# Cross-attention output projection: last eight columns computed in two token halves, with their split weights held on chip and the final norm and store done per half

A Trainium2 kernel in Tile, reviewed for correctness before it was run.

## The reference

~~~python
import jax, jax.numpy as jnp
from jax import lax
import numpy as np
D_MODEL = 4096
BATCH = 1
SEQ = 256
DEPTH = 1
CHUNK = 64
N_LEFT_CHUNKS = 8
BAND = N_LEFT_CHUNKS + 1
A_WIDTH = D_MODEL // 2
A_HEAD_DIM = 128
A_HEADS = A_WIDTH // A_HEAD_DIM
REL_MAX = 128
REL_SIZE = REL_MAX + CHUNK
B_WIDTH = D_MODEL - A_WIDTH
POOL_WINDOWS = (2, 4, 8, 16)
B_GROUPS = len(POOL_WINDOWS)
B_GROUP_DIM = B_WIDTH // B_GROUPS
MIX_WIDTH = A_WIDTH + B_WIDTH
IN_COLS = 4 * A_WIDTH + 2 * B_WIDTH
XA_HEADS = 4
XA_HEAD_DIM = D_MODEL // 16
XA_WIDTH = XA_HEADS * XA_HEAD_DIM
N_MEM = 256
EPS = 1e-6
NEG_INF = -1e30
kernel_name = "hybrid_chunked_attn_multiscale_pool_block"
def rmsnorm(x, g):
    xf = x.astype(jnp.float32)
    y = xf * lax.rsqrt(jnp.mean(xf * xf, axis=-1, keepdims=True) + EPS)
    return (y * g.astype(jnp.float32)).astype(x.dtype)
def chunked_rel_attention(q, k, v, rel_bias):
    b, s, h, dh = q.shape
    nc = s // CHUNK
    qc = (q * (dh ** -0.5)).reshape(b, nc, CHUNK, h, dh)
    pad = ((0, 0), (N_LEFT_CHUNKS * CHUNK, 0), (0, 0), (0, 0))
    kp = jnp.pad(k, pad).reshape(b, nc + N_LEFT_CHUNKS, CHUNK, h, dh)
    vp = jnp.pad(v, pad).reshape(b, nc + N_LEFT_CHUNKS, CHUNK, h, dh)
    band_idx = jnp.arange(nc)[:, None] + jnp.arange(BAND)[None, :]
    kb = kp[:, band_idx].reshape(b, nc, BAND * CHUNK, h, dh)
    vb = vp[:, band_idx].reshape(b, nc, BAND * CHUNK, h, dh)
    scores = jnp.einsum('bcqhd,bckhd->bchqk', qc, kb).astype(jnp.float32)
    qi = jnp.arange(CHUNK)[:, None]
    kj = jnp.arange(BAND * CHUNK)[None, :]
    dist = qi + N_LEFT_CHUNKS * CHUNK - kj
    rel_idx = jnp.clip(dist, -(CHUNK - 1), REL_MAX) + (CHUNK - 1)
    bias = rel_bias[:, rel_idx].astype(jnp.float32)
    key_chunk = jnp.arange(nc)[:, None] + jnp.repeat(jnp.arange(BAND), CHUNK)[None, :] - N_LEFT_CHUNKS
    valid = (key_chunk >= 0)[None, :, None, None, :]
    scores = jnp.where(valid, scores + bias[None, None], NEG_INF)
    probs = jax.nn.softmax(scores, axis=-1).astype(v.dtype)
    out = jnp.einsum('bchqk,bckhd->bcqhd', probs, vb)
    return out.reshape(b, s, h * dh)
def multiscale_pool(u, w_pool, pool_scale):
    b, s, c = u.shape
    uf = u.astype(jnp.float32)
    cs = jnp.pad(jnp.cumsum(uf, axis=1), ((0, 0), (1, 0), (0, 0)))
    t = jnp.arange(s)
    groups = []
    for gi, w in enumerate(POOL_WINDOWS):
        lo, hi = gi * B_GROUP_DIM, (gi + 1) * B_GROUP_DIM
        start = jnp.maximum(t + 1 - w, 0)
        count = (t + 1 - start).astype(jnp.float32)
        mean = (cs[:, 1:, lo:hi] - cs[:, start, lo:hi]) / count[None, :, None]
        groups.append(mean - uf[:, :, lo:hi])
    d = jnp.stack(groups, axis=2).astype(u.dtype)
    y = jnp.einsum('bsgi,gio->bsgo', d, w_pool).reshape(b, s, c)
    return y * pool_scale
def mixer_sublayer(x, g_pre, w_in, rel_bias, w_pool, pool_scale, w_out, g_post):
    b, s, _ = x.shape
    h = rmsnorm(x, g_pre)
    proj = h @ w_in
    q, k, v, gate_a, u_b, gate_b = jnp.split(
        proj, [A_WIDTH, 2 * A_WIDTH, 3 * A_WIDTH, 4 * A_WIDTH, 4 * A_WIDTH + B_WIDTH], axis=-1)
    shp = (b, s, A_HEADS, A_HEAD_DIM)
    att = chunked_rel_attention(q.reshape(shp), k.reshape(shp), v.reshape(shp), rel_bias)
    y_a = att * jax.nn.silu(gate_a)
    y_b = multiscale_pool(u_b, w_pool, pool_scale) * jax.nn.silu(gate_b)
    y = jnp.concatenate([y_a, y_b], axis=-1) @ w_out
    return x + rmsnorm(y, g_post)
def memory_xattn_sublayer(x, m, g_pre, w_xq, w_xk, w_xv, w_xo, g_post):
    b, s, _ = x.shape
    h = rmsnorm(x, g_pre)
    q = (h @ w_xq).reshape(b, s, XA_HEADS, XA_HEAD_DIM) * (XA_HEAD_DIM ** -0.5)
    k = (m @ w_xk).reshape(b, m.shape[1], XA_HEADS, XA_HEAD_DIM)
    v = (m @ w_xv).reshape(b, m.shape[1], XA_HEADS, XA_HEAD_DIM)
    scores = jnp.einsum('bshd,bmhd->bhsm', q, k).astype(jnp.float32)
    probs = jax.nn.softmax(scores, axis=-1).astype(v.dtype)
    out = jnp.einsum('bhsm,bmhd->bshd', probs, v).reshape(b, s, XA_WIDTH)
    return x + rmsnorm(out @ w_xo, g_post)
def setup_inputs(seed: int = 0) -> dict:
    key = jax.random.key(seed)
    ks = jax.random.split(key, 18)
    f32 = jnp.float32
    def nrm(k, shape, scale):
        return jax.random.normal(k, shape, f32) * scale
    def gain(k, shape):
        return 1.0 + 0.05 * jax.random.normal(k, shape, f32)
    return {
        "x": nrm(ks[0], (BATCH, SEQ, D_MODEL), 1.0),
        "mem": nrm(ks[1], (BATCH, N_MEM, D_MODEL), 1.0),
        "g_mix_pre": gain(ks[2], (DEPTH, D_MODEL)),
        "w_in": nrm(ks[3], (DEPTH, D_MODEL, IN_COLS), D_MODEL ** -0.5),
        "rel_bias": nrm(ks[4], (DEPTH, A_HEADS, REL_SIZE), 0.5),
        "w_pool": nrm(ks[5], (DEPTH, B_GROUPS, B_GROUP_DIM, B_GROUP_DIM), B_GROUP_DIM ** -0.5),
        "pool_scale": gain(ks[6], (DEPTH, B_WIDTH)),
        "w_out": nrm(ks[7], (DEPTH, MIX_WIDTH, D_MODEL), MIX_WIDTH ** -0.5),
        "g_mix_post": gain(ks[8], (DEPTH, D_MODEL)),
        "g_xa_pre": gain(ks[9], (DEPTH, D_MODEL)),
        "g_mem": gain(ks[10], (DEPTH, D_MODEL)),
        "w_xq": nrm(ks[11], (DEPTH, D_MODEL, XA_WIDTH), D_MODEL ** -0.5),
        "w_xk": nrm(ks[12], (DEPTH, D_MODEL, XA_WIDTH), D_MODEL ** -0.5),
        "w_xv": nrm(ks[13], (DEPTH, D_MODEL, XA_WIDTH), D_MODEL ** -0.5),
        "w_xo": nrm(ks[14], (DEPTH, XA_WIDTH, D_MODEL), XA_WIDTH ** -0.5),
        "g_xa_post": gain(ks[15], (DEPTH, D_MODEL)),
    }
def reference(x, mem, g_mix_pre, w_in, rel_bias, w_pool, pool_scale, w_out, g_mix_post,
              g_xa_pre, g_mem, w_xq, w_xk, w_xv, w_xo, g_xa_post):
    for layer in range(DEPTH):
        x = mixer_sublayer(x, g_mix_pre[layer], w_in[layer], rel_bias[layer], w_pool[layer],
                           pool_scale[layer], w_out[layer], g_mix_post[layer])
        m = rmsnorm(mem, g_mem[layer])
        x = memory_xattn_sublayer(x, m, g_xa_pre[layer], w_xq[layer], w_xk[layer], w_xv[layer],
                                  w_xo[layer], g_xa_post[layer])
    return x
_drawn_inputs = setup_inputs
def setup_inputs(seed=0):
    import zlib
    import numpy as np
    out = dict(_drawn_inputs(seed))
    spreads = {}
    factors = {}
    for name, (base, spread) in spreads.items():
        noise = np.random.default_rng([zlib.crc32(name.encode()), seed]).standard_normal(out[name].shape)
        drawn = base * np.exp(spread * noise) if base else spread * noise
        out[name] = __import__('jax').numpy.asarray(drawn.astype(out[name].dtype))
    for name, factor in factors.items():
        out[name] = (out[name] * factor).astype(out[name].dtype)
    return out
~~~

## The kernel before

This version passed the check below.

~~~python
from contextlib import ExitStack
import numpy as np
import concourse.bass as bass
import concourse.tile as tile
from concourse import mybir
from concourse._compat import with_exitstack
from concourse.masks import make_identity
F32 = mybir.dt.float32
F32R = mybir.dt.float32r
AF = mybir.ActivationFunctionType
OP = mybir.AluOpType
AX = mybir.AxisListType
P = 128
S = 256
D = 4096
KT = D // P
NH = 16
HD = 128
XH = 4
XHD = 256
CHUNK = 64
REL_MAX = 128
EPS = 1e-6
SUB = 1024
WINDOWS = (2, 4, 8, 16)
NEG_INF = -1e30
G_MIX_PRE, G_MIX_POST, G_XA_PRE, G_MEM, G_XA_POST = 0, 32, 64, 96, 128
POOL_SCALE = 160
INV_COUNT = 176
NVEC = INV_COUNT + 4 * 16
XV_REST = 24
XO_HEAD = 6
OUT_HEAD = 4
def stream_order():
    def cols(kind, c):
        return [[(kind, c, 8 * s + i) for i in range(8)] for s in range(KT // 8)]
    def strip(kind, g, k):
        return [(kind, g, k), (kind, g, k + 1)]
    def pool(g):
        return [[("pool", g, c + j, i) for j in range(2) for i in range(4)] for c in (0, 2)]
    subs = []
    for hg in range(4):
        subs += [strip("v", hg, k) for k in range(0, KT, 2)]
        for h in range(4 * hg, 4 * hg + 4):
            for c in (h, 16 + h, 48 + h):
                subs += cols("in", c)
    xv = [strip("xv", 0, k) for k in range(0, KT, 2)]
    for g in range(4):
        for j, c in enumerate([64 + 4 * g + j for j in range(4)] + [80 + 4 * g + j for j in range(4)]):
            subs += cols("in", c)
            if j % 2 if g else j == 7:
                subs.append(xv.pop(0))
        if g < 3:
            subs += pool(g)
    subs += xv
    for k in (0, 4):
        for c in range(0, OUT_HEAD, 2):
            subs += [[("out", c + j, k + i) for j in range(2) for i in range(4)]]
    for k in range(8, KT, 8):
        if k == 16:
            subs += pool(3)
        subs += [[("out", c, k + i) for i in range(8)] for c in range(OUT_HEAD)]
    for c in range(OUT_HEAD, KT):
        subs += cols("out", c)
    for k in range(0, KT, 2):
        subs += [[("xk", k)], [("xk", k + 1)]]
        if k < XV_REST:
            subs += [strip("xv", 1, k)]
    for c in range(8):
        subs += cols("xq", c)
    subs += [strip("xv", 1, k) for k in range(XV_REST, KT, 2)]
    for k in (0, 4):
        for c in range(0, XO_HEAD, 2):
            subs += [[("xo", c + j, k + i) for j in range(2) for i in range(4)]]
    for c in range(XO_HEAD, KT):
        subs += [[("xo", c, i) for i in range(8)]]
    return subs
@with_exitstack
def block_kernel(ctx: ExitStack, tc: tile.TileContext, x, mem, ws, relb, vecs, out):
    nc = tc.nc
    subs = stream_order()
    n = len(subs)
    LA = 3
    WB = LA + 1
    RAWB = 4
    XB = 3
    MB = 6
    const = ctx.enter_context(tc.tile_pool(name="const", bufs=1))
    big = ctx.enter_context(tc.tile_pool(name="big", bufs=1))
    wpool = ctx.enter_context(tc.tile_pool(name="wpool", bufs=1))
    xin = ctx.enter_context(tc.tile_pool(name="xin", bufs=XB))
    com = ctx.enter_context(tc.tile_pool(name="com", bufs=1))
    psum = ctx.enter_context(tc.tile_pool(name="psum", bufs=1, space=bass.MemoryType.PSUM))
    ctx.enter_context(tc.manual_schedule())
    free_banks = [f"b{j}" for j in range(8)]
    owner = {}
    def bank(name):
        tag = free_banks.pop(0)
        t = psum.tile([P, 512], F32, tag=tag, name=name)
        owner[id(t)] = (tag, t)
        return t
    def done(t):
        free_banks.append(owner.pop(id(t))[0])
    def buf(tag, shape, name, dtype=F32, bufs=1):
        return com.tile(shape, dtype, tag=tag, name=name, bufs=bufs)
    tasks, firsts = {}, {}
    def at(i, f, *a):
        tasks.setdefault(i, []).append((f, a))
    def first_at(i, f, *a):
        firsts.setdefault(i, []).append((f, a))
    def halves(name):
        t = [big.tile([P, 16, 512], F32R, tag=f"A{j}", name=f"{name}{j}") for j in range(2)]
        def part(kt, k=1):
            return t[kt // 16][:, kt % 16:kt % 16 + k, :]
        return part
    def pairs(ap):
        return ap.rearrange("p (a b) -> p a b", b=S)
    raws, Hs, Ls = {}, {}, {}
    def load_sub(s, cuts=1):
        if s < n:
            raws[s] = wpool.tile([P, SUB], F32, tag="raw", name="raw", bufs=RAWB)
            w = SUB // cuts
            for j in range(cuts):
                nc.sync.dma_start(raws[s][:, j * w:j * w + w], ws[s][:, j * w:j * w + w])
    def split_sub(s, cuts=1):
        if s >= n:
            return
        r = raws.pop(s)
        h = wpool.tile([P, SUB], F32R, tag="wh", name="wh", bufs=WB)
        l = wpool.tile([P, SUB], F32R, tag="wl", name="wl", bufs=WB)
        w = SUB // cuts
        for j in range(cuts):
            c = slice(j * w, j * w + w)
            nc.scalar.copy(h[:, c], r[:, c])
            nc.vector.tensor_sub(l[:, c], r[:, c], h[:, c].bitcast(F32))
        Hs[s], Ls[s] = h, l
    def load_x(src, c, store, tag, eng=None):
        store[c] = xin.tile([P, 2, S], F32, tag=tag, name=tag, bufs=XB)
        (eng or nc.sync).dma_start(store[c], src[c])
    def split_act(dst, src, g):
        nc.scalar.activation(dst[:, :S], src, AF.Copy, scale=g)
        nc.vector.scalar_tensor_tensor(dst[:, S:], src, g, dst[:, :S].bitcast(F32), op0=OP.mult, op1=OP.subtract)
    class Rms:
        def __init__(self, name):
            self.name = name
            self.acc = None
        def square(self, src):
            if self.acc is None:
                self.acc = buf("acc", [P, 2, S], f"acc_{self.name}")
                nc.scalar.activation(self.acc, src, AF.Square)
                self.sq = None
            else:
                self.sq = buf("sq", [P, 2, S], "sq", bufs=2)[:, :src.shape[1], :]
                nc.scalar.activation(self.sq, src, AF.Square)
        def add(self):
            if self.sq is not None:
                nc.vector.tensor_add(self.acc, self.acc, self.sq)
                self.sq = None
        def sums(self, src=None, first=True, last=True):
            if first:
                self.p = bank("ms")
            src = self.acc if src is None else src
            for t in range(2):
                for j in range(src.shape[1]):
                    nc.tensor.matmul(self.p[:, t:t + 1], src[:, j, t * P:(t + 1) * P], ones[:, 0:1],
                                     start=first and t + j == 0, stop=last and j == src.shape[1] - 1,
                                     skip_group_check=True)
        def root(self):
            v = const.tile([P, 2], F32, name=f"v_{self.name}")
            nc.vector.tensor_scalar(v, self.p[:, 0:2], 1.0 / D, EPS, op0=OP.mult, op1=OP.add)
            done(self.p)
            self.r = const.tile([P, 2], F32, name=f"r_{self.name}")
            nc.gpsimd.tensor_tensor(out=self.r, in0=v, in1=half, op=OP.pow)
            self.dg = buf("dg", [P, 2, P], "dg")
            nc.vector.tensor_mul(self.dg, ident[:, None, :].to_broadcast([P, 2, P]),
                                 self.r[:, :, None].to_broadcast([P, 2, P]))
        def spread(self):
            self.q = bank("mr")
            nc.tensor.matmul(self.q[:, :S], ones, self.dg.rearrange("p a b -> p (a b)"), start=True, stop=True)
        def keep(self):
            self.R = buf("R", [P, S], f"R_{self.name}", bufs=2)
            nc.scalar.copy(self.R, self.q[:, :S])
            done(self.q)
        def all_at(self, i):
            at(i, self.sums)
            first_at(i + 1, self.root)
            at(i + 2, self.spread)
            first_at(i + 3, self.keep)
    def mm_cols(acc, H, L, kk, X, first, last):
        w = slice(kk * P, kk * P + P)
        nc.tensor.matmul(acc, H[:, w], X, start=first, stop=last, skip_group_check=True)
        nc.tensor.matmul(acc[:, :S], L[:, w], X[:, :S], start=False, stop=last, skip_group_check=True)
    def mm_strip(accs, H, L, kk, X, first, last):
        w = slice(kk * 512, kk * 512 + 512)
        for t in range(2):
            xh = X[:, t * P:(t + 1) * P]
            xl = X[:, S + t * P:S + (t + 1) * P]
            nc.tensor.matmul(accs[t], xh, H[:, w], start=first, stop=False)
            nc.tensor.matmul(accs[t], xl, H[:, w], start=False, stop=False)
            nc.tensor.matmul(accs[t], xh, L[:, w], start=False, stop=last)
    def mm_xk(accs, H, L, X, first, last):
        for j in range(8):
            o = accs[j // 2][:, (j % 2) * S:(j % 2) * S + S]
            w = slice(j * P, j * P + P)
            nc.tensor.matmul(o, H[:, w], X[:, :S], start=first and j % 2 == 0, stop=False, skip_group_check=True)
            nc.tensor.matmul(o, H[:, w], X[:, S:], start=False, stop=False, skip_group_check=True)
            nc.tensor.matmul(o, L[:, w], X[:, :S], start=False, stop=last, skip_group_check=True)
    def gather(acc, dst):
        t = buf("t1", [P, S], "t1", bufs=2)
        nc.scalar.copy(t, acc[:, S:])
        nc.vector.tensor_add(dst, acc[:, :S], t)
        done(acc)
    accs = {}
    where = {}
    for i, s in enumerate(subs):
        for t in s:
            where.setdefault(t[:-1], {})[t[-1]] = i
    def begin(*key):
        return min(where[key].values())
    def end(*key):
        return max(where[key].values())
    xch = {}
    rx = Rms("x")
    def x_prep(c):
        for j in range(2):
            kt = 2 * c + j
            split_act(xHL(kt)[:, 0, :], xch[c][:, j, :], gv[:, G_MIX_PRE + kt:G_MIX_PRE + kt + 1])
    def x_stat(c):
        rx.square(xch.pop(c))
        rx.add()
    rx.all_at(KT // 2 - LA + 2)
    hd = {}
    def split_copy(h, l, src):
        nc.scalar.copy(h, src)
        nc.vector.tensor_sub(l, src, h.bitcast(F32))
    def head_v(hg):
        a = accs.pop(("v", hg))
        hd["v", hg] = v = buf("v", [P, 2, 512], "v")
        for t in range(2):
            nc.scalar.activation(v[:, t, :], a[t], AF.Copy, scale=rx.r[:, t:t + 1])
            done(a[t])
    def head_v_split(hg):
        hd["vs", hg] = [buf(tag, [P, 512], "vhl", dtype=F32R) for tag in ("m4", "xt")]
        split_copy(*hd["vs", hg], hd["v", hg][:, 0, :])
    def scaled(key, dst, R):
        s = buf("t2", [P, S], "t2")
        gather(accs.pop(key), s)
        nc.vector.tensor_mul(dst, s, R.R)
    def head_qk(h, j):
        if j == 0:
            hd["qk", h] = buf("m0", [P, 2, S], "qk")
        scaled(("in", 16 * j + h), hd["qk", h][:, j, :], rx)
    def head_bias(h):
        hd["b", h] = buf("m1", [P, 512], "rb")[:, :384]
        nc.sync.dma_start(hd["b", h], relb[h])
    def head_qk_split(h):
        if "hl" not in hd:
            hd["hl"] = buf("d", [P, 4, 512], "ahl", dtype=F32R)
        d, qk = hd["hl"], hd["qk", h]
        split_copy(d[:, 0, :S], d[:, 0, S:], qk[:, 1, :])
        split_copy(d[:, 1, :P], d[:, 1, P:S], qk[:, 0, P:])
    def mm3(o, w, wl, x, xl, start, stop):
        nc.tensor.matmul(o, w, x, start=start, stop=False, skip_group_check=True)
        nc.tensor.matmul(o, w, xl, start=False, stop=False, skip_group_check=True)
        nc.tensor.matmul(o, wl, x, start=False, stop=stop, skip_group_check=True)
    def head_scores(h):
        p, d = bank("sc"), hd["hl"]
        qk = hd.pop(("qk", h))
        nc.tensor.matmul(p[:, 0:P], qk[:, 0, 0:P], qk[:, 1, 0:P], start=True, stop=False, skip_group_check=True)
        mm3(p[:, P:384], d[:, 1, :P], d[:, 1, P:S], d[:, 0, :S], d[:, 0, S:], False, True)
        hd["s", h] = p
    parts = (slice(0, P), slice(P, 384))
    def head_max(h):
        e, p = buf("m2", [P, 512], "pr")[:, :384], hd.pop(("s", h))
        nc.vector.scalar_tensor_tensor(e, p[:, :384], HD ** -0.5, hd.pop(("b", h)), op0=OP.mult, op1=OP.add)
        done(p)
        st = buf("st", [P, 8], "st", bufs=2)
        for t, c in enumerate(parts):
            nc.vector.reduce_max(st[:, t:t + 1], e[:, c], axis=AX.X)
        nc.vector.tensor_scalar(st[:, 2:4], st[:, 0:2], -1.0, None, op0=OP.mult)
        hd["p", h] = e, st
    def head_exp(h):
        e, st = hd["p", h]
        for t, c in enumerate(parts):
            nc.scalar.activation(e[:, c], e[:, c], AF.Exp, bias=st[:, 2 + t:3 + t], accum_out=st[:, 4 + t:5 + t])
    def head_soft(h):
        e, st = hd.pop(("p", h))
        nc.vector.reciprocal(st[:, 6:8], st[:, 4:6])
        for t, c in enumerate(parts):
            nc.vector.tensor_scalar(e[:, c], e[:, c], st[:, 6 + t:7 + t], None, op0=OP.mult)
        hd["p", h] = e
    def head_turn(h):
        p, e = bank("pt"), hd.pop(("p", h))
        for j in range(3):
            nc.tensor.transpose(p[:, j * P:(j + 1) * P], e[:, j * P:(j + 1) * P], ident)
        hd["pt", h] = p
    def head_turned(h):
        t, p, d = buf("m3", [P, 512], "ptc")[:, :P], hd.pop(("pt", h)), hd["hl"]
        split_copy(d[:, 2, :S], d[:, 2, S:], p[:, :S])
        nc.scalar.copy(t, p[:, S:384])
        done(p)
        hd["pt", h] = t
    def head_att(h):
        p, v, t, d = bank("at"), hd["v", h // 4], hd.pop(("pt", h)), hd["hl"]
        vs = hd["vs", h // 4]
        c = slice((h % 4) * P, (h % 4) * P + P)
        mm3(p[:, :S], vs[0][:, c], vs[1][:, c], d[:, 2, :S], d[:, 2, S:], True, False)
        nc.tensor.matmul(p[:, P:S], v[:, 1, c], t, start=False, stop=True, skip_group_check=True)
        hd["at", h] = p
    ge = {}
    def silu_in(key):
        ge[key] = buf("ge", [P, 2, S], "ge")
        scaled(key, ge[key][:, 0, :], rx)
    def silu_exp(key):
        t = ge[key]
        nc.scalar.activation(t[:, 1, :], t[:, 0, :], AF.Exp, scale=-1.0)
    def silu(key, dst, scale=None):
        t = ge.pop(key)
        g, e = t[:, 0, :], t[:, 1, :]
        nc.vector.tensor_scalar(e, e, 1.0, None, op0=OP.add)
        nc.vector.reciprocal(e, e)
        if scale is None:
            nc.vector.tensor_mul(dst, g, e)
        else:
            nc.vector.scalar_tensor_tensor(dst, g, scale, e, op0=OP.mult, op1=OP.mult)
    def head_gate(h):
        hd["g", h] = buf("m5", [P, 512], "sg")[:, :S]
        silu(("in", 48 + h), hd["g", h])
    def head_y(h):
        p = hd.pop(("at", h))
        nc.vector.tensor_mul(yT["y"][:, h, :], p[:, :S], hd.pop(("g", h)))
        done(p)
    for hg in range(4):
        at(end("v", hg) + 1, head_v, hg)
        at(end("v", hg) + 4, head_v_split, hg)
    for h in range(NH):
        eq, ek, eg = (end("in", c) for c in (h, 16 + h, 48 + h))
        at(eq + 1, head_bias, h)
        at(eq + 1, head_qk, h, 0)
        at(ek + 1, head_qk, h, 1)
        at(ek + 2, head_qk_split, h)
        at(ek + 4, head_scores, h)
        at(ek + 5, head_max, h)
        at(eg + 1, silu_in, ("in", 48 + h))
        at(ek + 6, head_exp, h)
        at(eg + 2, silu_exp, ("in", 48 + h))
        at(ek + 7, head_soft, h)
        at(eg + 4, head_gate, h)
        at(ek + 9, head_turn, h)
        at(ek + 10, head_turned, h)
        at(ek + 12, head_att, h)
        at(ek + 13, head_y, h)
    pg = {}
    def pool_u(g, c):
        if "uw" not in pg:
            pg["uw"] = buf("uw", [P, 8, S + 16], "uw")
            nc.vector.memset(pg["uw"][:, :, 0:16], 0.0)
        scaled(("in", 64 + 4 * g + c), pg["uw"][:, c, 16:], rx)
    def pool_sum(g, b, j):
        step, o = 1 << j, 4 + 2 * (1 - j % 2)
        src = pg["uw"][:, o:o + 2, :] if j else pg["uw"][:, 2 * b:2 * b + 2, :]
        o = 4 + 2 * (j % 2)
        nc.vector.tensor_add(pg["uw"][:, o:o + 2, 16:], src[:, :, 16:], src[:, :, 16 - step:S + 16 - step])
    def pool_d(g, b):
        if b == 0:
            pg["d", g] = buf("d", [P, 4, 512], "d", dtype=F32R)
        u = pg["uw"][:, 2 * b:2 * b + 2, :]
        o = 4 + 2 * (g % 2)
        w = pg["uw"][:, o:o + 2, :]
        f = buf("f", [P, 2, 16], "f")
        ic = gv[:, INV_COUNT + 16 * g:INV_COUNT + 16 * g + 16][:, None, :].to_broadcast([P, 2, 16])
        nc.vector.tensor_mul(f, w[:, :, 16:32], ic)
        d = w[:, :, 16:]
        nc.vector.scalar_tensor_tensor(d, d, 1.0 / WINDOWS[g], u[:, :, 16:], op0=OP.mult, op1=OP.subtract)
        nc.vector.tensor_sub(d[:, :, 0:16], f, u[:, :, 16:32])
    def pool_split(g, b):
        o = 4 + 2 * (g % 2)
        d = pg["uw"][:, o:o + 2, 16:]
        hl = pg["d", g][:, 2 * b:2 * b + 2, :]
        nc.scalar.copy(hl[:, :, :S], d)
        nc.vector.tensor_sub(hl[:, :, S:], d, hl[:, :, :S].bitcast(F32))
    def pool_gate(g, c):
        if c == 0:
            pg["g", g] = buf("v", [P, 4, S], "pg")
        k = POOL_SCALE + 4 * g + c
        silu(("in", 80 + 4 * g + c), pg["g", g][:, c, :], gv[:, k:k + 1])
    def pool_y(g, c):
        s = buf("t2", [P, S], "t2")
        gather(accs.pop(("pool", g, c)), s)
        nc.vector.tensor_mul(yT["y"][:, 16 + 4 * g + c, :], s, pg["g", g][:, c, :])
    for g in range(4):
        for c in range(4):
            at(end("in", 64 + 4 * g + c) + 1, pool_u, g, c)
            at(end("in", 80 + 4 * g + c) + 1, silu_in, ("in", 80 + 4 * g + c))
            at(end("in", 80 + 4 * g + c) + 2, silu_exp, ("in", 80 + 4 * g + c))
            at(end("in", 80 + 4 * g + c) + (10 if g == 3 and c == 3 else 3), pool_gate, g, c)
            at(end("pool", g, c) + 1, pool_y, g, c)
        for b in range(2):
            e = end("in", 64 + 4 * g + 3)
            slots = [e + k for k in ((2, 3, 4, 6, 8), (10, 11, 12, 14, 15))[b]]
            for j in range(g + 1):
                at(slots[j], pool_sum, g, b, j)
            at(slots[g + 1], pool_d, g, b)
            at(slots[g + 1] + 1, pool_split, g, b)
    mch, mHL = {}, {}
    rm = Rms("m")
    count = [0]
    def m_prep(kt, stat):
        mHL[kt] = buf(f"m{count[0] % MB}", [P, 512], "mhl", dtype=F32R)
        count[0] += 1
        split_act(mHL[kt], mch[kt // 2][:, kt % 2, :], gv[:, G_MEM + kt:G_MEM + kt + 1])
        if kt % 2:
            c = mch.pop(kt // 2)
            if stat:
                rm.square(c)
    def m_pass(slots, stat=False):
        for kt, i, j in slots:
            if kt % 2 == 0:
                at(j, load_x, mem, kt // 2, mch, "min")
            at(i, m_prep, kt, stat)
            if stat and kt % 2:
                at(i + 1, rm.add)
    lead = {k: 2 if k >= KT - 2 else 3 if k >= KT - 4 else 4 for k in range(KT)}
    m_pass([(k, i - lead[k], i - lead[k] - 3) for k, i in sorted(where["xv", 0].items())], True)
    rm.all_at(end("xv", 0) + 3)
    m_pass([(k, i - 3, i - 6) for k, i in sorted(where["xk",].items())])
    m_pass([(k, i - 2, i - 4) for k, i in sorted(where["xv", 1].items()) if k >= XV_REST])
    kv = {}
    def xk_keep():
        kv["k"] = buf("d", [P, 8, S], "k")
        for j, a in enumerate(accs.pop(("xk",))):
            nc.vector.tensor_mul(kv["k"][:, 2 * j:2 * j + 2, :], pairs(a), rm.R[:, None, :].to_broadcast([P, 2, S]))
            done(a)
    def xv_keep(s):
        if s == 0:
            kv["v"] = buf("uw", [P, 8, S], "xv")
        for t, a in enumerate(accs.pop(("xv", s))):
            o = 4 * t + 2 * s
            nc.scalar.activation(kv["v"][:, o:o + 2, :], pairs(a), AF.Copy, scale=rm.r[:, t:t + 1])
            done(a)
    at(end("xk") + 1, xk_keep)
    for s in range(2):
        at(end("xv", s) + (1 if s else 4), xv_keep, s)
    yT = {}
    ry = Rms("y")
    def y_split(kt):
        if kt == 0:
            yT["hl"] = halves("yHL")
        dst, y = yT["hl"](kt, 2), yT["y"][:, kt:kt + 2, :]
        nc.scalar.copy(dst[:, :, :S], y)
        nc.vector.tensor_sub(dst[:, :, S:], y, dst[:, :, :S].bitcast(F32))
    for c in range(KT // 2):
        at(begin("out", 0) + (c - 4 if 7 <= c < 14 else c - 3), y_split, 2 * c)
    def out_keep(c):
        if c == 0:
            yT["x2"] = big.tile([P, KT, S], F32, tag="Y", name="x2")
        gather(accs.pop(("out", c)), yT["x2"][:, c, :])
    def out_sq(c):
        ry.square(yT["x2"][:, c:c + 2, :])
    def out_add(c):
        ry.add()
        for k in (c, c + 1):
            nc.vector.tensor_scalar(yT["x2"][:, k, :], yT["x2"][:, k, :], gv[:, G_MIX_POST + k:G_MIX_POST + k + 1],
                                    None, op0=OP.mult)
    for c in range(KT):
        at(end("out", c) + 1, out_keep, c)
        if c % 2:
            at(end("out", c) + 2, out_sq, c - 1)
            at(end("out", c) + 3, out_add, c - 1)
    e_out = end("out", KT - 1)
    ry.all_at(e_out + 5)
    x2c, h2 = {}, {}
    r2 = Rms("2")
    def x2_sum(c):
        if c == 0:
            h2["hl"] = halves("h2HL")
        t = yT["x2"][:, 2 * c:2 * c + 2, :]
        nc.vector.tensor_mul(t, t, ry.R[:, None, :].to_broadcast([P, 2, S]))
        nc.vector.tensor_add(t, t, x2c.pop(c))
    def x2_split(c):
        r2.square(yT["x2"][:, 2 * c:2 * c + 2, :])
        for kt in (2 * c, 2 * c + 1):
            split_act(h2["hl"](kt)[:, 0, :], yT["x2"][:, kt, :], gv[:, G_XA_PRE + kt:G_XA_PRE + kt + 1])
        r2.add()
    b = e_out + 8
    room = begin("xq", 0) - b
    for c in range(KT // 2):
        i = b + (c * room) // (KT // 2)
        at(i - 4, load_x, x, c, x2c, "xin")
        at(i, x2_sum, c)
        at(i + 1, x2_split, c)
    r2.all_at(begin("xq", 0) + 1)
    xa = {}
    def xq_keep(c):
        if c == 0:
            xa["qe"] = buf("v", [P, 2, 512], "qe")
        scaled(("xq", c), xa["qe"][:, 0, (c % 2) * S:(c % 2) * S + S], r2)
    sc = XHD ** -0.5
    def xa_scores(h):
        p, q, k = bank("xs"), pairs(xa["qe"][:, 0, :]), kv["k"]
        for i in range(2):
            for j in range(2):
                nc.tensor.matmul(p[:, i * S:(i + 1) * S], q[:, j, i * P:(i + 1) * P], k[:, 2 * h + j, :],
                                 start=j == 0, stop=j == 1)
        xa["s", h] = p
    def xa_max(h):
        xa["st"] = buf("st", [P, 8], "xst", bufs=2)
        nc.vector.reduce_max(xa["st"][:, 0:2], pairs(xa["s", h]), axis=AX.X)
        nc.vector.tensor_scalar(xa["st"][:, 2:4], xa["st"][:, 0:2], -sc, None, op0=OP.mult)
    def xa_exp(h):
        p, e, st = xa.pop(("s", h)), pairs(xa["qe"][:, 1, :]), xa["st"]
        for i in range(2):
            nc.scalar.activation(e[:, i, :], p[:, i * S:(i + 1) * S], AF.Exp, bias=st[:, 2 + i:3 + i], scale=sc,
                                 accum_out=st[:, 4 + i:5 + i])
        done(p)
        xa["e", h] = e, st
    def xa_soft(h):
        e, st = xa.pop(("e", h))
        nc.vector.reciprocal(st[:, 6:8], st[:, 4:6])
        for i in range(2):
            nc.vector.tensor_scalar(e[:, i, :], e[:, i, :], st[:, 6 + i:7 + i], None, op0=OP.mult)
        xa["p", h] = e
    def xa_turn(h):
        p, e = bank("xt"), xa.pop(("p", h))
        for j in range(2):
            for i in range(2):
                nc.tensor.transpose(p[:, j * S + i * P:j * S + (i + 1) * P], e[:, i, j * P:(j + 1) * P], ident)
        xa["pt", h] = p
    def xa_turned(h):
        t, p = buf(("ge", "xt")[h % 2], [P, 2, S], "xtc"), xa.pop(("pt", h))
        nc.scalar.copy(t, pairs(p))
        done(p)
        xa["pt", h] = t
    def xa_att(h):
        p, t = bank("xat"), xa.pop(("pt", h))
        for d in range(2):
            for j in range(2):
                v = kv["v"][:, 4 * j + h, d * P:(d + 1) * P]
                nc.tensor.matmul(p[:, d * S:(d + 1) * S], v, t[:, j, :], start=j == 0, stop=j == 1)
        xa["at", h] = p
    def xa_out(h):
        if h == 0:
            xa["o"] = big.tile([P, 8, 512], F32R, tag="A1", name="xoHL")
        a = xa.pop(("at", h))
        p, o = pairs(a), xa["o"][:, 2 * h:2 * h + 2, :]
        nc.scalar.copy(o[:, :, :S], p)
        nc.vector.tensor_sub(o[:, :, S:], p, o[:, :, :S].bitcast(F32))
        done(a)
    for c in range(8):
        at(end("xq", c) + (1 if c else 2), xq_keep, c)
    e = end("xq", 7)
    for h in range(XH):
        i = end("xq", 2 * h + 1)
        at(i + 2, xa_scores, h)
        first_at(i + 3, xa_max, h)
        at(i + 3, xa_exp, h)
        first_at(i + 4, xa_soft, h)
    for h in (0, 1):
        i = end("xq", 2 * h + 1)
        at(i + 5, xa_turn, h)
        first_at(i + 6, xa_turned, h)
        at(e + 1, xa_att, h)
        first_at(e + 2, xa_out, h)
    at(e + 1, xa_turn, 2)
    first_at(e + 2, xa_turned, 2)
    at(e + 5, xa_turn, 3)
    first_at(e + 6, xa_turned, 3)
    e = end("xv", 1)
    for h in (2, 3):
        at(e + 2, xa_att, h)
        first_at(e + 3, xa_out, h)
    rz = Rms("z")
    def xo_keep(c):
        if c == 0:
            yT["y2"] = big.tile([P, KT, S], F32, tag="A0", name="y2")
        gather(accs.pop(("xo", c)), yT["y2"][:, c, :])
    def xo_sq(c, k=2):
        rz.square(yT["y2"][:, c:c + k, :])
    def xo_add(c):
        if c < KT - 2:
            rz.add()
        for k in (c, c + 1):
            nc.vector.tensor_scalar(yT["y2"][:, k, :], yT["y2"][:, k, :], gv[:, G_XA_POST + k:G_XA_POST + k + 1],
                                    None, op0=OP.mult)
    for c in range(KT):
        e = end("xo", c) + 1
        at(e, xo_keep, c)
        if c == KT - 2:
            at(e + 1, xo_sq, c, 1)
        if c % 2 and c < KT - 1:
            at(e + 1, xo_sq, c - 1)
            first_at(e + 2, xo_add, c - 1)
    def finish():
        rz.sums(last=False)
        rz.sums(rz.sq, first=False, last=False)
        xo_sq(KT - 1, 1)
        rz.sums(rz.sq, first=False)
        rz.root()
        rz.spread()
        xo_add(KT - 2)
        R = rz.q[:, :S][:, None, :]
        y, z = yT["y2"], yT["x2"]
        def scale(a, b):
            nc.vector.tensor_mul(y[:, a:b, :], y[:, a:b, :], R.to_broadcast([P, b - a, S]))
        def add(eng, a, b):
            eng.tensor_add(y[:, a:b, :], y[:, a:b, :], z[:, a:b, :])
            (nc.scalar if eng is nc.gpsimd else nc.sync).dma_start(out[:, a:b, :], y[:, a:b, :])
        v, g = nc.vector, nc.gpsimd
        plan = ((scale, 0, 2), (add, v, 0, 2), (scale, 2, 4), (scale, 4, 8), (add, g, 4, 8), (add, v, 2, 4),
                (scale, 8, 12), (scale, 12, 16), (add, g, 12, 16), (add, v, 8, 12), (scale, 16, 20),
                (scale, 20, 24), (add, g, 20, 24), (add, v, 16, 20), (scale, 24, 28), (add, g, 24, 26),
                (scale, 28, 32), (add, v, 26, 28), (add, v, 28, 30), (add, v, 30, 32))
        for f, *a in plan:
            f(*a)
        done(rz.q)
    at(n, finish)
    def mm(i):
        H, L = Hs.pop(i), Ls.pop(i)
        for kk, t in enumerate(subs[i]):
            kind, key, kt = t[0], t[:-1], t[-1]
            first, last = kt == 0, kt == {"pool": 3, "xo": 7}.get(kind, KT - 1)
            if kind == "xk":
                if first:
                    accs[key] = [bank("xk") for _ in range(4)]
                mm_xk(accs[key], H, L, mHL[kt], first, last)
                continue
            strip = kind in ("v", "xv")
            if first:
                accs[key] = [bank("va"), bank("vb")] if strip else bank("acc")
            if kind == "xv":
                X = mHL[kt]
            elif kind in ("v", "in"):
                X = xHL(kt)[:, 0, :]
            elif kind == "pool":
                X = pg["d", key[1]][:, kt, :]
            elif kind == "out":
                X = yT["hl"](kt)[:, 0, :]
            elif kind == "xq":
                X = h2["hl"](kt)[:, 0, :]
            else:
                X = xa["o"][:, kt, :]
            (mm_strip if strip else mm_cols)(accs[key], H, L, kk, X, first, last)
    gv = const.tile([P, NVEC], F32, name="gv")
    nc.sync.dma_start(gv, vecs)
    load_x(x, 0, xch, "xin", nc.scalar)
    load_sub(0, 2)
    for s in range(1, RAWB):
        if s < XB:
            load_x(x, s, xch, "xin")
        load_sub(s)
    ident = const.tile([P, P], F32, name="ident")
    make_identity(nc, ident)
    ones = const.tile([P, P], F32, name="ones")
    nc.vector.memset(ones, 1.0)
    half = const.tile([P, 2], F32, name="half")
    nc.vector.memset(half, -0.5)
    nc.scalar.activation(const.tile([P, 2], F32, name="warm"), half, AF.Exp)
    w = bank("warm")
    for _ in range(10):
        nc.tensor.matmul(w[:, :P], ones, ones, start=True, stop=True)
    done(w)
    xHL = halves("xHL")
    yT["y"] = big.tile([P, KT, S], F32, tag="Y", name="y")
    for i in range(-LA, n + 1):
        s = i + LA
        for f, a in firsts.pop(i, []):
            f(*a)
        if s < KT // 2:
            x_prep(s)
        split_sub(s, 1 if s else 2)
        if s < KT // 2:
            x_stat(s)
            if s + XB < KT // 2:
                load_x(x, s + XB, xch, "xin")
        load_sub(s + RAWB)
        for f, a in tasks.pop(i, []):
            f(*a)
        if 0 <= i < n:
            mm(i)
    assert not tasks and not firsts, (sorted(tasks), sorted(firsts))
def weight_stream(w):
    def cols(a):
        return np.ascontiguousarray(a.reshape(a.shape[0] // P, P, -1))
    w_in, w_out, w_xo = cols(w["w_in"][0]), cols(w["w_out"][0]), cols(w["w_xo"][0])
    w_xq, w_xk, w_xv = cols(w["w_xq"][0]), cols(w["w_xk"][0]), cols(w["w_xv"][0])
    pool = [cols(w["w_pool"][0, g]) for g in range(4)]
    subs = stream_order()
    ws = np.empty((len(subs), P, SUB), np.float32)
    tiles = {"in": w_in, "out": w_out, "xq": w_xq, "xo": w_xo}
    for i, s in enumerate(subs):
        o = 0
        for t in s:
            kt = t[-1]
            if t[0] == "v":
                a = w_in[kt][:, 4096 + 512 * t[1]:4096 + 512 * t[1] + 512]
            elif t[0] == "xv":
                a = w_xv[kt][:, 512 * t[1]:512 * t[1] + 512]
            elif t[0] == "xk":
                a = w_xk[kt]
            elif t[0] == "pool":
                a = pool[t[1]][kt][:, P * t[2]:P * t[2] + P]
            else:
                a = tiles[t[0]][kt][:, P * t[1]:P * t[1] + P]
            ws[i, :, o:o + a.shape[1]] = a
            o += a.shape[1]
        assert o == SUB
    return ws
def bias_tiles(rel_bias):
    def tile_of(q0, nk):
        q, k = q0 + np.arange(P)[:, None], np.arange(nk)[None, :]
        b = rel_bias[0][:, np.clip(q - k, -(CHUNK - 1), REL_MAX) + CHUNK - 1]
        return np.where((k // CHUNK <= q // CHUNK)[None], b, np.float32(NEG_INF))
    return np.ascontiguousarray(np.concatenate([tile_of(0, P), tile_of(P, S)], axis=2).astype(np.float32))
def kernel(**inputs):
    import concourse.bacc as bacc
    from concourse.bass_utils import run_bass_kernel_spmd
    w = {k: np.asarray(v) for k, v in inputs.items()}
    def tokens(a):
        t = a[0].T.reshape(KT // 2, 2, P, S)
        return np.ascontiguousarray(t.transpose(0, 2, 1, 3))
    vecs = np.empty((P, NVEC), np.float32)
    for o, name in ((G_MIX_PRE, "g_mix_pre"), (G_MIX_POST, "g_mix_post"), (G_XA_PRE, "g_xa_pre"), (G_MEM, "g_mem"),
                    (G_XA_POST, "g_xa_post"), (POOL_SCALE, "pool_scale")):
        v = w[name][0].reshape(-1, P).T
        vecs[:, o:o + v.shape[1]] = v
    for g, win in enumerate(WINDOWS):
        vecs[:, INV_COUNT + 16 * g:INV_COUNT + 16 * g + 16] = 1.0 / np.minimum(np.arange(16) + 1, win)
    arrays = {
        "x_dram": tokens(w["x"]),
        "mem_dram": tokens(w["mem"]),
        "ws_dram": weight_stream(w),
        "relb_dram": bias_tiles(w["rel_bias"]),
        "vecs_dram": vecs,
    }
    nc = bacc.Bacc("TRN2", target_bir_lowering=False, num_devices=1)
    args = [nc.dram_tensor(k, a.shape, mybir.dt.from_np(a.dtype), kind="ExternalInput").ap() for k, a in arrays.items()]
    args.append(nc.dram_tensor("out_dram", (P, KT, S), F32, kind="ExternalOutput").ap())
    with tile.TileContext(nc) as tc:
        block_kernel(tc, *args)
    r = run_bass_kernel_spmd(nc, [arrays], core_ids=[0])
    o = r.results[0]["out_dram"]
    return np.ascontiguousarray(o.transpose(2, 1, 0).reshape(1, S, D))
~~~

## The change

The last eight column tiles of the final projection are computed twice, first for tokens 0–127 and then for tokens 128–255. The RMS norm, residual add and store of the first half can then overlap the matmuls of the second half. The eight split weight tiles stay resident: four in the existing `wh`/`wl` ring, two in the free upper half of the `A1` buffer, and one each in the retired `d` and `uw` buffers. A small `HalfRms` class produces the norm factor for one token half.

~~~diff
--- before.py
+++ after.py
@@ -30,8 +30,9 @@
 NVEC = INV_COUNT + 4 * 16
 XV_REST = 24
 XO_HEAD = 6
 OUT_HEAD = 4
+TAIL = 8
 def stream_order():
     def cols(kind, c):
         return [[(kind, c, 8 * s + i) for i in range(8)] for s in range(KT // 8)]
     def strip(kind, g, k):
@@ -115,8 +116,9 @@
         return part
     def pairs(ap):
         return ap.rearrange("p (a b) -> p a b", b=S)
     raws, Hs, Ls = {}, {}, {}
+    held = {}
     def load_sub(s, cuts=1):
         if s < n:
             raws[s] = wpool.tile([P, SUB], F32, tag="raw", name="raw", bufs=RAWB)
             w = SUB // cuts
@@ -125,10 +127,13 @@
     def split_sub(s, cuts=1):
         if s >= n:
             return
         r = raws.pop(s)
-        h = wpool.tile([P, SUB], F32R, tag="wh", name="wh", bufs=WB)
-        l = wpool.tile([P, SUB], F32R, tag="wl", name="wl", bufs=WB)
+        if s in held:
+            h, l = held[s]()
+        else:
+            h = wpool.tile([P, SUB], F32R, tag="wh", name="wh", bufs=WB)
+            l = wpool.tile([P, SUB], F32R, tag="wl", name="wl", bufs=WB)
         w = SUB // cuts
         for j in range(cuts):
             c = slice(j * w, j * w + w)
             nc.scalar.copy(h[:, c], r[:, c])
@@ -185,8 +190,28 @@
             at(i, self.sums)
             first_at(i + 1, self.root)
             at(i + 2, self.spread)
             first_at(i + 3, self.keep)
+    class HalfRms:
+        def __init__(self, name, acc):
+            self.name, self.acc = name, acc
+        def sums(self, src, first, last):
+            if first:
+                self.p = bank("ms")
+            for j in range(src.shape[1]):
+                nc.tensor.matmul(self.p[:, 0:1], src[:, j, :], ones[:, 0:1], start=first and j == 0,
+                                 stop=last and j == src.shape[1] - 1, skip_group_check=True)
+        def root(self):
+            v = const.tile([P, 1], F32, name=f"v_{self.name}")
+            nc.vector.tensor_scalar(v, self.p[:, 0:1], 1.0 / D, EPS, op0=OP.mult, op1=OP.add)
+            done(self.p)
+            r = const.tile([P, 1], F32, name=f"r_{self.name}")
+            nc.gpsimd.tensor_tensor(out=r, in0=v, in1=half[:, 0:1], op=OP.pow)
+            self.dg = buf("dg", [P, 2, P], "dg")[:, 0, :]
+            nc.vector.tensor_scalar(self.dg, ident, r[:, 0:1], None, op0=OP.mult)
+        def spread(self):
+            self.q = bank("mr")
+            nc.tensor.matmul(self.q[:, :P], ones, self.dg, start=True, stop=True)
     def mm_cols(acc, H, L, kk, X, first, last):
         w = slice(kk * P, kk * P + P)
         nc.tensor.matmul(acc, H[:, w], X, start=first, stop=last, skip_group_check=True)
         nc.tensor.matmul(acc[:, :S], L[:, w], X[:, :S], start=False, stop=last, skip_group_check=True)
@@ -539,9 +564,9 @@
                 nc.tensor.matmul(p[:, d * S:(d + 1) * S], v, t[:, j, :], start=j == 0, stop=j == 1)
         xa["at", h] = p
     def xa_out(h):
         if h == 0:
-            xa["o"] = big.tile([P, 8, 512], F32R, tag="A1", name="xoHL")
+            xa["o"] = big.tile([P, 16, 512], F32R, tag="A1", name="xoHL")
         a = xa.pop(("at", h))
         p, o = pairs(a), xa["o"][:, 2 * h:2 * h + 2, :]
         nc.scalar.copy(o[:, :, :S], p)
         nc.vector.tensor_sub(o[:, :, S:], p, o[:, :, :S].bitcast(F32))
@@ -568,54 +593,120 @@
     e = end("xv", 1)
     for h in (2, 3):
         at(e + 2, xa_att, h)
         first_at(e + 3, xa_out, h)
+    def hold_upper(j):
+        r = xa["o"][:, 8 + 4 * j:12 + 4 * j, :].rearrange("p a b -> p (a b)")
+        return r[:, :SUB], r[:, SUB:]
+    def hold_com(tag):
+        r = buf(tag, [P, 2, SUB], "wtail", dtype=F32R)
+        return r[:, 0, :], r[:, 1, :]
+    for j in range(2):
+        held[n - TAIL + j] = lambda j=j: hold_upper(j)
+    held[n - TAIL + 2] = lambda: hold_com("d")
+    held[n - TAIL + 3] = lambda: hold_com("uw")
     rz = Rms("z")
     def xo_keep(c):
         if c == 0:
             yT["y2"] = big.tile([P, KT, S], F32, tag="A0", name="y2")
         gather(accs.pop(("xo", c)), yT["y2"][:, c, :])
     def xo_sq(c, k=2):
         rz.square(yT["y2"][:, c:c + k, :])
     def xo_add(c):
-        if c < KT - 2:
-            rz.add()
+        rz.add()
         for k in (c, c + 1):
             nc.vector.tensor_scalar(yT["y2"][:, k, :], yT["y2"][:, k, :], gv[:, G_XA_POST + k:G_XA_POST + k + 1],
                                     None, op0=OP.mult)
-    for c in range(KT):
+    first_tail = KT - TAIL
+    for c in range(first_tail):
         e = end("xo", c) + 1
         at(e, xo_keep, c)
-        if c == KT - 2:
-            at(e + 1, xo_sq, c, 1)
-        if c % 2 and c < KT - 1:
+        if c % 2:
             at(e + 1, xo_sq, c - 1)
             first_at(e + 2, xo_add, c - 1)
-    def finish():
-        rz.sums(last=False)
-        rz.sums(rz.sq, first=False, last=False)
-        xo_sq(KT - 1, 1)
-        rz.sums(rz.sq, first=False)
-        rz.root()
-        rz.spread()
-        xo_add(KT - 2)
-        R = rz.q[:, :S][:, None, :]
-        y, z = yT["y2"], yT["x2"]
-        def scale(a, b):
-            nc.vector.tensor_mul(y[:, a:b, :], y[:, a:b, :], R.to_broadcast([P, b - a, S]))
-        def add(eng, a, b):
-            eng.tensor_add(y[:, a:b, :], y[:, a:b, :], z[:, a:b, :])
-            (nc.scalar if eng is nc.gpsimd else nc.sync).dma_start(out[:, a:b, :], y[:, a:b, :])
-        v, g = nc.vector, nc.gpsimd
-        plan = ((scale, 0, 2), (add, v, 0, 2), (scale, 2, 4), (scale, 4, 8), (add, g, 4, 8), (add, v, 2, 4),
-                (scale, 8, 12), (scale, 12, 16), (add, g, 12, 16), (add, v, 8, 12), (scale, 16, 20),
-                (scale, 20, 24), (add, g, 20, 24), (add, v, 16, 20), (scale, 24, 28), (add, g, 24, 26),
-                (scale, 28, 32), (add, v, 26, 28), (add, v, 28, 30), (add, v, 30, 32))
-        for f, *a in plan:
-            f(*a)
-        done(rz.q)
-    at(n, finish)
+    hz, tsq = [None, None], [None, None]
+    def tok(t):
+        return slice(t * P, t * P + P)
+    def tail_keep(c, t):
+        a = accs.pop(("xo", c, t))
+        s = buf("t1", [P, S], "t1", bufs=2)[:, :P]
+        nc.scalar.copy(s, a[:, P:2 * P])
+        nc.vector.tensor_add(yT["y2"][:, c, tok(t)], a[:, :P], s)
+        done(a)
+    def tail_sq(c, t, k):
+        tsq[t] = buf("sq", [P, 2, S], "sq", bufs=2)[:, :k, :P]
+        nc.scalar.activation(tsq[t], yT["y2"][:, c:c + k, tok(t)], AF.Square)
+    def tail_add(t):
+        nc.vector.tensor_add(rz.acc[:, :, tok(t)], rz.acc[:, :, tok(t)], tsq[t])
+    def tail_gain(c, t):
+        y = yT["y2"][:, c, tok(t)]
+        nc.vector.tensor_scalar(y, y, gv[:, G_XA_POST + c:G_XA_POST + c + 1], None, op0=OP.mult)
+    def tail_single(c, t):
+        a = rz.acc[:, 0:1, tok(t)]
+        nc.vector.tensor_add(a, a, tsq[t])
+        tail_gain(c, t)
+    def tail_norm(t):
+        hz[t] = HalfRms(f"z{t}", rz.acc[:, :, tok(t)])
+        hz[t].sums(hz[t].acc, True, False)
+    def tail_last(t):
+        tail_sq(KT - 1, t, 1)
+        tail_gain(KT - 1, t)
+        hz[t].sums(tsq[t], False, True)
+        hz[t].root()
+    def tail_spread(t):
+        hz[t].spread()
+    def tail_scale(t, a, b):
+        y = yT["y2"][:, a:b, tok(t)]
+        nc.vector.tensor_mul(y, y, hz[t].q[:, :P][:, None, :].to_broadcast([P, b - a, P]))
+        if b == KT:
+            done(hz[t].q)
+    def tail_out(t, eng, a, b):
+        y = yT["y2"][:, a:b, tok(t)]
+        eng.tensor_add(y, y, yT["x2"][:, a:b, tok(t)])
+        (nc.scalar if eng is nc.gpsimd else nc.sync).dma_start(out[:, a:b, tok(t)], y)
+    v, g = nc.vector, nc.gpsimd
+    for t in range(2):
+        for j in range(TAIL):
+            c, i = first_tail + j, n - TAIL + t * TAIL + j
+            at(i + 1, tail_keep, c, t)
+            if c < KT - 1:
+                if j % 2:
+                    at(i + 1, tail_sq, c - 1, t, 2)
+                    at(i + 2, tail_add, t)
+                    at(i + 2, tail_gain, c - 1, t)
+                    at(i + 2, tail_gain, c, t)
+                elif c == KT - 2:
+                    at(i + 1, tail_sq, c, t, 1)
+                    at(i + 2, tail_single, c, t)
+        e = n + t * TAIL
+        at(e if t else e + 1, tail_norm, t)
+        at(e if t else e + 1, tail_last, t)
+        at(e if t else e + 2, tail_spread, t)
+    e = n + 3
+    plan = ((v, 0, 8), (g, 8, 12), (v, 12, 20), (g, 20, 24), (v, 24, 32))
+    for i, (eng, a, b) in enumerate(plan):
+        at(e + i, tail_scale, 0, a, b)
+        at(e + i, tail_out, 0, eng, a, b)
+    e = n + TAIL
+    s_, o_ = tail_scale, tail_out
+    for f, *a in ((s_, 0, 4), (o_, v, 0, 4), (s_, 4, 12), (o_, g, 4, 12), (s_, 12, 16), (s_, 16, 24), (o_, v, 12, 16),
+                  (o_, g, 20, 24), (s_, 24, 32), (o_, v, 16, 20), (o_, v, 24, 28), (o_, v, 28, 30), (o_, v, 30, 32)):
+        at(e, f, 1, *a)
+    def mm_tail(i):
+        t = int(i >= n)
+        s = i - t * TAIL
+        H, L = Hs[s], Ls[s]
+        c = subs[s][0][1]
+        acc = accs["xo", c, t] = bank("acc")
+        for kk in range(8):
+            w = slice(kk * P, kk * P + P)
+            X = pairs(xa["o"][:, kk, :])[:, :, tok(t)]
+            nc.tensor.matmul(acc[:, :2 * P], H[:, w], X, start=kk == 0, stop=kk == 7, skip_group_check=True)
+            nc.tensor.matmul(acc[:, :P], L[:, w], X[:, 0, :], start=False, stop=kk == 7, skip_group_check=True)
     def mm(i):
+        if i >= n - TAIL:
+            mm_tail(i)
+            return
         H, L = Hs.pop(i), Ls.pop(i)
         for kk, t in enumerate(subs[i]):
             kind, key, kt = t[0], t[:-1], t[-1]
             first, last = kt == 0, kt == {"pool": 3, "xo": 7}.get(kind, KT - 1)
@@ -660,9 +751,9 @@
         nc.tensor.matmul(w[:, :P], ones, ones, start=True, stop=True)
     done(w)
     xHL = halves("xHL")
     yT["y"] = big.tile([P, KT, S], F32, tag="Y", name="y")
-    for i in range(-LA, n + 1):
+    for i in range(-LA, n + TAIL + 1):
         s = i + LA
         for f, a in firsts.pop(i, []):
             f(*a)
         if s < KT // 2:
@@ -674,9 +765,9 @@
                 load_x(x, s + XB, xch, "xin")
         load_sub(s + RAWB)
         for f, a in tasks.pop(i, []):
             f(*a)
-        if 0 <= i < n:
+        if 0 <= i < n + TAIL:
             mm(i)
     assert not tasks and not firsts, (sorted(tasks), sorted(firsts))
 def weight_stream(w):
     def cols(a):
~~~

## The check

The check is the build for the chip, then a run in the instruction-level simulator with its race detector on. The run must end, and the outputs must be finite and agree with the reference within bounds. The ways it can end:

A. it passes
B. a data race: two accesses to the same memory (SBUF, PSUM or DRAM) that nothing orders, a PSUM bank conflict among them
C. a semaphore race: a wait that different increments can meet, or an increment or clear that is not ordered with a wait and can change what the wait sees
D. deadlock or hang: instructions wait on each other for ever, whether the build finds the cycle, the simulator stops, or the run times out
E. NaN or inf turns up in an output or on the way
F. wrong values: finite, but they differ from the reference by more than the check allows
G. a read of memory that was never written or still holds another tile's data, or an access out of bounds
H. the build refuses the kernel: no space, an operand or instruction that the hardware rules do not allow, or a check of the builder such as low-precision accumulation
I. the chip stops the program with an error

## The review, before the run

**Held weights.** The last eight substreams are `xo` columns 24..31, each with kt 0..7, so `subs[s][0][1]` is the right column.
- With LA = 3, sub n-8 is split at trip n-11 and sub n-1 at trip n-4.
- Subs n-4..n-1 take the four ring slots of n-12..n-9. Each of those was last read at a trip before its slot is overwritten: n-12 is read at trip n-12 and its slot is rewritten at n-7. Nothing allocates from the ring afterwards, so `H, L = Hs[s], Ls[s]` without a pop is safe through n+7.

**Borrowed buffers.**
- `d`: `kv["k"]` is last read by `xa_scores(3)` at n-35; the new tile is written at n-9.
- `uw`: `kv["v"]` is last read by `xa_att` at n-31; the new tile is written at n-8. It needs 8192 bytes against the tag's 8704.
- `A1`: `xa_out` writes rows 0..7 and `hold_upper` uses rows 8..11 and 12..15. The enlarged tile equals the old slot size of 32 KiB, and `h2HL1` is last read at n-37, before the tile's first write.
- All three are F32R and are written by the same copy and subtract as the ring tiles.

**SBUF space.** The pools total roughly 207 KiB of the 208 KiB usable on the Trainium skill's SBUF page. The change adds two tiny constants net: four `[P, 1]` tiles replace two `[P, 2]`. With 32-byte rounding, about 900 bytes remain.

**PSUM.** `mm_tail` opens one bank per trip and `tail_keep` frees it on the next, before the next `bank("acc")`. The norm adds one bank, freed inside `root`. `spread` adds another, freed at `b == KT`. No more than three are live.
- The start matmul covers `acc[:, :2 * P]`; the L matmul accumulates into the first 128 of those columns. This agrees with the skill's PSUM page on the first matmul clearing the bank's bits.
- `HalfRms.sums` has one start, then two plain accumulations.

**Task order, half 0.**
- The ordinary column 23 is added to `rz.acc` at the start of n-6; the first `tail_add` is at n-5.
- At n-1, `tail_add` and the gains (registered for j=5) precede `tail_sq(30)` (j=6), so `tsq[0]` is not overwritten early.
- At n, `tail_single` adds column 30 and column 31 is gathered. At n+1, `tail_norm` and `tail_last` run. Each square precedes its gain.
- The two `sq` slots always have their older tile consumed first.

**Task order, half 1.** At n+8 the registration order is `tail_single`, `tail_keep(31)`, norm, last, spread, then the output list. The loop ends at n+8, so no task is left over and the assertion holds.

**Coverage.** Half 0 stores 0–8, 8–12, 12–20, 20–24, 24–32. Half 1 stores 0–4, 4–12, 12–16, 16–20, 20–24, 24–28, 28–30, 30–32. Every range is scaled once beforehand. Half-0 stores read `y2[:, :, tok(0)]`, while half 1 writes only `tok(1)`, so in-flight DMA bytes are never rewritten. The DRAM pieces are disjoint.

**Numerics.** `X = pairs(...)[:, :, tok(t)]` gives 128 high then 128 low columns. `tail_keep` adds the two halves, reproducing H·hi + L·hi + H·lo. `ones` times the diagonal `dg` broadcasts r per token as before. The divisor is still D.

**Names.** Rebinding `v` and `g` in the outer scope does no harm: the nested functions use parameters or locals, and the lambdas bind `j`.

**Least trusted place.** `nc.tensor.matmul(acc[:, :2 * P], H[:, w], X, ...)` passes a three-dimensional moving operand `[P, 2, 128]` against a two-dimensional output of 256 columns. Every earlier matmul here uses flat operands; `dg` was even flattened explicitly. The access pattern is legal (dim 0 steps partitions, later dims step elements) and the free sizes match. Only a strict shape check in the builder would refuse it.

A 80%, B 4%, C 1%, D 3%, E 1%, F 3%, G 2%, H 6%, I 0%

Forecast: A

## The result

The version passed the check. It also gave the right result on a Trainium2 chip.

## Why

The version passed in the simulator and gave the right result on the chip, so the points below explain a result already known. No run with a part left out is shown. Each broken variant named below is therefore reasoned from the code and was not run. The version before the change passed too, which vouches for the unchanged path up to column 23.

**Weights read twice.** `H, L = Hs[s], Ls[s]` reads sub `n-8+j` at trip `n-8+j` and again at trip `n+j`. The ring has `WB = LA + 1` = 4 slots. Subs `n-8` to `n-5` bypass it through `held`, so subs `n-4` to `n-1` are its last four users and nothing takes their slots afterwards. Had all eight used the ring, the split of `n-4` would have needed the slot of `n-8` before its second read.

**Borrowed buffers.** The old readers finish before the new writes.
- `end("xq", 7)` is `n-37`, so `xa_scores(3)` last reads `kv["k"]` at `n-35`. The `d` tile is rewritten at `n-9`.
- `end("xv", 1)` is `n-33`, so `xa_att` last reads `kv["v"]` at `n-31`. The `uw` tile is rewritten at `n-8`.
- `xa_out` fills rows 0..7 of `A1`, and `hold_upper` hands out only rows 8..15. The tag was already 16 rows long because of `halves`.

The binding `lambda j=j: hold_upper(j)` matters. With a late-bound `j`, both lambdas would see the value 7 that the later loop `for j in range(TAIL)` leaves behind, and `hold_upper(7)` would ask for rows 36 to 39 of a 16-row tile.

**Order inside a trip.** Tasks run in the order in which they were registered. At trip `n-1`, `tail_add` for columns 28 and 29 was registered at j=5, before `tail_sq` for column 30 at j=6. The reverse order would have replaced `tsq[0]` before it was added. At trip `n+8`, the order is `tail_single`, `tail_keep` of column 31, `tail_norm`, `tail_last`, `tail_spread`, then the output list. Each square is taken before `tail_gain` scales the same data, so the mean uses ungained values in both halves.

**Column 23 joins the sum in time.** `xo_add(22)` runs as a first task at `n-6`, and the first `tail_add` comes at `n-5`. Dropping the guard in `xo_add` is safe because that function now serves only columns 0 to 23.

**Accumulation in PSUM.** `start=kk == 0` on the 256-column matmul opens the bank. The L matmul then adds onto the first 128 columns, whose bits are already set. Had the L matmul carried a second start, H·hi and H·lo of the first step would have lost their partial sums. `tail_keep` adds the two halves, so each value is H·hi + L·hi + H·lo as before.

**Stores beside compute.** Half 0 scales, adds and stores `tok(0)` while half 1 gathers into `tok(1)` of the same `y2` tile. These bytes are disjoint, as are the DRAM pieces. Every stored range has been scaled earlier in its list.

**The three-dimensional moving operand.** `X` has shape `[P, 2, 128]` against a flat output of 256 columns. The build accepted it, and the values show that it is streamed in the order the code expects.

The evidence does not settle whether the change saves time, nor how much margin of space or error remained.

## On a chip

A simulator pass alone leaves open how the real engines overlap in time: the Trainium skill's page "PSUM — Partial Sum Buffer" says that colliding readers can get wrong data near the edge of the overlap window even without the error being raised. Here the result reports that the chip gave the right values too. Nothing shown reports more than that, such as the spread over repeated runs or the run time.

## The review in hindsight

The forecast was right. The deciding step was tracing trips with numbers: the last reads at `n-35`, `n-31` and `n-37` against the new writes, and the sentence "At n-1, `tail_add` and the gains (registered for j=5) precede `tail_sq(30)` (j=6), so `tsq[0]` is not overwritten early." Those close two places where reuse could have gone wrong.

The least trusted place, the three-dimensional moving operand, was rightly left as a question about the builder, since the layout itself had been checked; the run closed it. One small imprecision: "No more than three are live" is a loose bound for the tail. Counting by the code, one `acc` bank and one of `ms` or `mr` are live, which is two. It changes nothing in the conclusion.

## What to carry to other kernels

When a change makes data live longer so that it can be read a second time, count the ring's later allocations against its slots up to the last read, and find the last reader of every borrowed buffer by trip number. Where tasks are queued by trip, check the order in which tasks of the same trip were registered, above all around a variable that holds "the latest" tile. When one tile is finished in halves, check that stores of one half and writes of the other touch disjoint bytes. Check too that each half has taken its statistics before its data are scaled.
